# A change to a kernel

A Trainium2 kernel in raw Bass. Each change is traced through the code before it is run; then its result is given, and at the end why.

## The inputs

From the reference program:

~~~python
D_MODEL = 1024
BATCH = 1
SEQ = 256
DEPTH = 2
N_HEADS = 8
HEAD_DIM = 64
V_HEAD_DIM = 2 * HEAD_DIM
ATTN_QK_W = N_HEADS * 2 * HEAD_DIM
ATTN_V_W = N_HEADS * V_HEAD_DIM
Q_BLOCK = 128
CONV_W = 1024
CONV_K = 3
NUM_BUCKETS = 32
MAX_DISTANCE = 128
FF_DENSE = 2816
N_EXPERTS = 8
TOP_K = 2
FF_EXPERT = 3584
RMS_EPS = 1e-6
IN_W = 2 * ATTN_QK_W + ATTN_V_W + 3 * CONV_W + 2 * D_MODEL
N_DENSE_LAYERS = (DEPTH + 1) // 2
N_MOE_LAYERS = DEPTH // 2
kernel_name = "hybrid_diffattn_shortconv_moe_trunk"
_drawn_inputs = setup_inputs
def setup_inputs(seed: int = 0) -> dict:
    key = jax.random.key(seed)
    ks = jax.random.split(key, 17)
    f32 = jnp.float32
    nrm = lambda k, shape, s: (jax.random.normal(k, shape, f32) * s)
    x = jax.random.normal(ks[0], (BATCH, SEQ, D_MODEL), f32)
    rel_bias = nrm(ks[1], (NUM_BUCKETS, N_HEADS), 0.5)
    mix_norm_g = 1.0 + nrm(ks[2], (DEPTH, D_MODEL), 0.02)
    w_in = nrm(ks[3], (DEPTH, D_MODEL, IN_W), D_MODEL ** -0.5)
    lam_qk = nrm(ks[4], (DEPTH, 4, HEAD_DIM), 0.1)
    subln_g = 1.0 + nrm(ks[5], (DEPTH, V_HEAD_DIM), 0.02)
    conv_w = nrm(ks[6], (DEPTH, CONV_K, CONV_W), CONV_K ** -0.5)
    w_o_attn = nrm(ks[7], (DEPTH, ATTN_V_W, D_MODEL), ATTN_V_W ** -0.5)
    w_o_conv = nrm(ks[8], (DEPTH, CONV_W, D_MODEL), CONV_W ** -0.5)
    w_o = nrm(ks[9], (DEPTH, D_MODEL, D_MODEL), D_MODEL ** -0.5)
    ffn_norm_g = 1.0 + nrm(ks[10], (DEPTH, D_MODEL), 0.02)
    dense_w_gate_up = nrm(ks[11], (N_DENSE_LAYERS, D_MODEL, 2 * FF_DENSE), D_MODEL ** -0.5)
    dense_w_down = nrm(ks[12], (N_DENSE_LAYERS, FF_DENSE, D_MODEL), FF_DENSE ** -0.5)
    router_w = nrm(ks[13], (N_MOE_LAYERS, D_MODEL, N_EXPERTS), D_MODEL ** -0.5)
    expert_w_gate_up = nrm(ks[14], (N_MOE_LAYERS, N_EXPERTS, D_MODEL, 2 * FF_EXPERT), D_MODEL ** -0.5)
    expert_w_down = nrm(ks[15], (N_MOE_LAYERS, N_EXPERTS, FF_EXPERT, D_MODEL), FF_EXPERT ** -0.5)
    final_norm_g = 1.0 + nrm(ks[16], (D_MODEL,), 0.02)
    return {"x": x, "rel_bias": rel_bias, "mix_norm_g": mix_norm_g, "w_in": w_in,
            "lam_qk": lam_qk, "subln_g": subln_g, "conv_w": conv_w,
            "w_o_attn": w_o_attn, "w_o_conv": w_o_conv, "w_o": w_o,
            "ffn_norm_g": ffn_norm_g, "dense_w_gate_up": dense_w_gate_up,
            "dense_w_down": dense_w_down, "router_w": router_w,
            "expert_w_gate_up": expert_w_gate_up, "expert_w_down": expert_w_down,
            "final_norm_g": final_norm_g}
def setup_inputs(seed=0):
    import zlib
    import numpy as np
    out = dict(_drawn_inputs(seed))
    spreads = {}
    factors = {}
    for name, (base, spread) in spreads.items():
        noise = np.random.default_rng([zlib.crc32(name.encode()), seed]).standard_normal(out[name].shape)
        drawn = base * np.exp(spread * noise) if base else spread * noise
        out[name] = __import__('jax').numpy.asarray(drawn.astype(out[name].dtype))
    for name, factor in factors.items():
        out[name] = (out[name] * factor).astype(out[name].dtype)
    return out
~~~

## The kernel

This version passes the check below. Parts that the changes do not touch are left out, as marked.

~~~python
import math
from contextlib import ExitStack
import concourse.bass as bass
from concourse import mybir
P = 128
F32 = mybir.dt.float32
F32R = mybir.dt.float32r
I32 = mybir.dt.int32
ALU = mybir.AluOpType
ACT = mybir.ActivationFunctionType
AX = mybir.AxisListType.X
D = 1024
SEQ = 256
TT = SEQ // P
KC = D // P
HEADS = 8
HD = 64
NBUCKETS = 32
EPS = 1e-6
DEPTH = 2
FF = 2816
FE = 3584
EXPERTS = 8
CHUNK = 512
HALF = 2048
RAW = 6
SPLIT = 3
FFW = 256
FSTEPS = FF // FFW
MSTEPS = FE // CHUNK
SLOTS = 4
COLS = EXPERTS + SLOTS
# ... lines 33 to 38 stand in the diff
BLOCK_HALVES = 6 * MSTEPS
CYCLES = BLOCK_HALVES // RAW
MIX0 = (0, MIX_HALVES + DENSE_HALVES)
DENSE0 = MIX_HALVES
MOE0 = 2 * MIX_HALVES + DENSE_HALVES
UNIT = [("q", 0), ("k", 0), ("v", 0), ("q", 1), ("k", 1), ("v", 1), ("ch", 0), ("cc", 0), ("cb", 0),
        ("ch", 1), ("cc", 1), ("cb", 1), ("ga", 0), ("ga", 1), ("gc", 0), ("gc", 1),
        ("conv", 0), ("conv", 1), ("attn", 0), ("attn", 1), ("wo", 0), ("wo", 1)]
UNITS = len(UNIT)
W_IN_COL = {"q": 0, "k": D, "v": 2 * D, "ch": 3 * D, "cb": 4 * D, "cc": 5 * D, "ga": 6 * D, "gc": 7 * D}
S_CONV, S_ATTN, S_WO = (2 * UNIT.index((kind, 0)) for kind in ("conv", "attn", "wo"))
def unit_of(s):
    return (s // 2, s % 2) if s < S_WO else (UNITS - 2 + s % 2, (s - S_WO) // 2)
def last_half(u):
    return 2 * u + 1 if u < UNITS - 2 else MIX_HALVES - UNITS + u
def mixer_jobs():
    jobs = {s: [] for s in range(MIX_HALVES + 1)}
    for h in range(HEADS):
        a = 8 + 3 * h
        jobs[a].append(("scores", h))
        jobs[a + 2].append(("turn_w", h))
        jobs[a + 3].append(("values", h))
        jobs[a + 6].append(("turn_a", h))
    for s in jobs:
        jobs[s].sort(key=lambda j: ["scores", "turn_a", "values", "turn_w"].index(j[0]))
    for s, job in {2: ("turn_qk", 0), 4: ("turn_qk", 1), 9: ("turn_qk", 2), 10: ("turn_qk", 3),
                   16: ("turn_u", 0), 19: ("turn_b", 0), 22: ("turn_u", 1), 25: ("turn_b", 1),
                   38: ("turn_m", 0), 40: ("turn_m", 1)}.items():
        jobs[s].append(job)
    return jobs
JOBS = mixer_jobs()
JOB_BANKS = {"scores": (4, 5), "turn_w": (6,), "values": (7,), "turn_a": (6,),
             "turn_qk": (4, 5), "turn_u": (4, 5), "turn_b": (4, 5), "turn_m": (6, 7)}
# ... lines 72 to 84 left out
ACT_ROWS = {(layer, u): 2 * (6 * layer + i + 1) for layer in range(DEPTH) for i, u in enumerate(ROW_UNITS)}
# ... lines 86 to 90 left out
def build(nc, x, rel_bias, mix_norm_g, lam_qk, subln_g, conv_w, ffn_norm_g, router_w, final_norm_g,
          mix_slabs, dense_slabs, expert_slabs, bucket_of, out):
    lines = nc.dram_tensor("bias_lines", (HEADS, P, LINE), F32, kind="Internal").ap()
    with ExitStack() as ctx:
# ... lines 95 to 102 left out
        hT = sb("hT", [P, 2, KC * SEQ], F32R)
        aT_hi = sb("aT_hi", [P, KC * SEQ], F32R)
        aT_lo = sb("aT_lo", [P, KC * SEQ], F32R)
        cT_hi = sb("cT_hi", [P, KC * SEQ], F32R)
        cT_lo = sb("cT_lo", [P, KC * SEQ], F32R)
        rows = sb("rows", [P, TT * CHUNK])
        part = sb("part", [P, TT * CHUNK])
        prob = sb("prob", [P, 2, LINE])
        wgt = sb("wgt", [P, LINE])
        wgtT = sb("wgtT", [P, LINE])
        arow = sb("arow", [P, TT, P])
        squares = sb("squares", [P, TT, P])
        with ExitStack() as trunk:
            def shared(name, shape):
                return trunk.enter_context(nc.sbuf_tensor(name, shape, F32))
            q_buf = shared("q_buf", [P, KC * SEQ])
            k_buf = shared("k_buf", [P, KC * SEQ])
            v_buf = shared("v_buf", [P, KC * SEQ])
            bias = shared("bias", [P, HEADS, LINE])
            uT = shared("uT", [P, 4, SEQ + 2])
            yT = shared("yT", [P, KC * P])
# ... lines 124 to 127 left out
        before = sb("before", [P, P])
# ... lines 129 to 131 left out
        relb = sb("relb", [64, HEADS])
        gsub = sb("gsub", [P, DEPTH, P])
        conv_rows = sb("conv_rows", [DEPTH * 3 * KC, P])
        convT = sb("convT", [P, DEPTH, 3, KC])
        lam4 = sb("lam4", [P, 2, DEPTH])
        neg_lam = sb("neg_lam", [P, DEPTH])
# ... lines 138 to 146 left out
        rtr = sb("rtr", [P, KC * EXPERTS])
        rtr_parts = sb("rtr_parts", [P, KC, 2, EXPERTS], F32R)
# ... lines 149 to 151 left out
        earlier = sb("earlier", [P, EXPERTS, EXPERTS])
# ... lines 153 to 158 left out
        gap = sb("gap", [P, TT])
        places = sb("places", [P, 3, EXPERTS])
        key = sb("key", [P, EXPERTS])
        order_of = sb("order_of", [P, EXPERTS])
        narrow = sb("narrow", [P, EXPERTS])
        cap = sb("cap", [P, EXPERTS])
        over = sb("over", [P, EXPERTS])
        count_a = sb("count_a", [P, EXPERTS])
        count_b = sb("count_b", [P, EXPERTS])
        col_of = sb("col_of", [P, 2 * EXPERTS])
        within = sb("within", [P, TT, EXPERTS])
        gates = sb("gates", [P, TT, EXPERTS])
        src = sb("src", [P, 6, 2 * EXPERTS])
        seats = sb("seats", [P, 2 * TT + 1, COLS])
        seat = sb("seat", [P, 2 * TT + 1])
        ctl = sb("ctl", [P, 1 + COLS])
        ctl_i = sb("ctl_i", [P, 1 + COLS], I32)
        gate = sb("gate", [P, 1])
        bank = [ctx.enter_context(nc.psum_tensor(f"bank{b}", [P, CHUNK], F32)) for b in range(8)]
        def k_tok(buf):
            return buf[:, :].rearrange("p (k t) -> p k t", t=SEQ)
        def tok_d(buf):
            return buf[:, :].rearrange("p (t d) -> p t d", t=TT)
        def tok_c(buf):
            return buf[:, :].rearrange("p (t c) -> p t c", t=TT)
        def quad(ap):
            return ap.rearrange("p (c n) -> p c n", n=P)
        hT_hi, hT_lo = hT[:, 0, :], hT[:, 1, :]
        hrow, merged = tok_d(q_buf), tok_d(k_buf)
        qT, kT = k_tok(q_buf), k_tok(k_buf)
        v_rows, sig_conv = tok_d(v_buf), tok_d(k_buf)
        sig_attn = (tok_c(part), tok_c(rows))
# ... lines 191 to 197 stand in the diff
        ffT_hi, ffT_lo = cT_hi[:, 0:CHUNK], cT_lo[:, 0:CHUNK]
        y_hi, y_lo = cT_hi[:, CHUNK:CHUNK + D], cT_lo[:, CHUNK:CHUNK + D]
        pick_r = cT_hi[:, 1536:1792].rearrange("p (t j) -> p t j", t=TT)
        spread_r = cT_hi[:, 1792:2048].rearrange("p (t j) -> p t j", t=TT)
        pick = prob[:, 0, 0:256].rearrange("p (t j) -> p t j", t=TT)
        xg_hi, xg_lo = hT_hi[:, 0:D], hT_lo[:, 0:D]
        hr_hi, hr_lo = tok_d(aT_hi), tok_d(aT_lo)
        ff_hi, ff_lo = (ffT_hi, zero_r[:, :]), (ffT_lo, cT_lo[:, CHUNK + D:2 * CHUNK + D])
        ff_two = [hi.rearrange("p (j s) -> p j s", s=P) for hi in ff_hi]
        xg_two = xg_hi.rearrange("p (k s) -> p k s", s=P)
        xg_lo_k = xg_lo.rearrange("p (k s) -> p k s", s=P)
        gate_raw, up_raw = part[:, 0:CHUNK], part[:, CHUNK:2 * CHUNK]
        silu_T, prod_T = rows[:, 0:SEQ], rows[:, SEQ:2 * SEQ]
        upper, iota_x, fold = wgt[:, 0:P], wgt[:, P:2 * P], wgt[:, 2 * P:2 * P + NARROW]
        col_no = squares[:, :, :].rearrange("p t e -> p (t e)")[:, 0:COLS * 2 * EXPERTS].rearrange(
            "p (c e) -> p c e", c=COLS)
        wins, draws = beats[:, 0, :, :], ties[:, 0, :, :]
        terms = wgtT[:, 0:2 * COLS * 2 * EXPERTS].rearrange("p (r c e) -> p r c e", r=2, c=COLS)
        x_in = [sem(f"x_in{t}") for t in range(TT)]
        relb_in, bucket_in, lam_in, sub_in, conv_in, rtr_in, gain_in = (
            sem(n) for n in ("relb_in", "bucket_in", "lam_in", "sub_in", "conv_in", "rtr_in", "gain_in"))
        line_out, bias_in, out_sent = sem("line_out"), sem("bias_in"), sem("out_sent")
        landed = [sem(f"landed{i}") for i in range(RAW)]
        early_in = {MOE0 + i: sem(f"early_in{i}") for i in (3, 4)}
        hi_ready, lo_ready, half_used = sem("hi_ready"), sem("lo_ready"), sem("half_used")
        bank_full = {b: sem(f"bank_full{b}") for b in (4, 5, 6, 7)}
        const_ready = sem("const_ready")
        conv_ps, conv_sb = sem("conv_ps"), sem("conv_sb")
        sum_ps = sem("sum_ps")
        line_ps, line_sb, relb_ready = sem("line_ps"), sem("line_sb"), sem("relb_ready")
        gsub_ready, scaled = sem("gsub_ready"), sem("scaled")
        lam_sums, lam_exp = sem("lam_sums"), sem("lam_exp")
# ... lines 230 to 257 left out
        early_raw = {MOE0 + 3: v_buf[:, :], MOE0 + 4: bias_flat[:, 0:HALF]}
        moe_hi = {0: w_hi[:, 0, :], 1: w_hi[:, 1, :], 2: w_hi[:, 2, :], 3: e_k[:, :],
                  4: hT[:, :, KC * P:2 * KC * P], 5: e_q[:, :]}
# ... lines 261 to 272 left out
        def load_half(sp, n, src, cyc=0, slot_free=False):
# ... lines 274 to 280 left out
        def hi_slot_free(act, n, cyc, opening):
# ... lines 282 to 284 left out
            elif opening and n == MOE0 + 2:
                job_in_bank(act, DEPTH - 1, ("turn_m", 1), 7)
# ... lines 287 to 294 left out
        def split_hi(act, n, cyc=0):
# ... lines 296 to 301 left out
            if n >= MOE0 and n % RAW == 4:
                act.activation(hi_slot(n), in_pair(raw_of(n, early)),
                               ACT.Copy).then_inc(hi_ready, 1)
            else:
                act.activation(hi_slot(n), raw_of(n, early), ACT.Copy).then_inc(hi_ready, 1)
# ... lines 307 to 336 left out
        def job_out(eng, layer, job):
            kind, i = job
            head, both = HEADS * layer + i, 2 * layer + i
# ... lines 340 to 347 left out
            elif kind == "turn_qk":
                eng.wait_ge(qk_ready, 2 * (4 * layer + i) + 2)
            elif kind == "turn_u":
                eng.wait_ge(uT_ready, 2 * both + 2)
            elif kind == "turn_b":
                eng.wait_ge(c_ready, 2 * both + 2)
            else:
                eng.wait_ge(mT_lo_ready, 2 * both + 2)
        def job_in_bank(eng, layer, job, b):
            eng.wait_ge(bank_full[b], BANK_USES[b] * layer + BANK_AT[job, b])
        def rows_turned(eng, layer, s):
            past = [j for t in range(s) for j in JOBS[t] if j[0] in TURNS_OF_ROWS]
            if past:
                job_in_bank(eng, layer, past[-1], 5)
        def mixer_source(layer, s):
            return mix_slabs[layer, s]
        def bank_quads(b):
            return bank[b][:, :].rearrange("p (c n) -> p c n", n=P)
        block = ctx.enter_context(nc.Block())
        @block.sync
        def _(sp):
            for t in range(TT):
                sp.dma_start(X[:, t, :], x[0, P * t:P * t + P, :]).then_inc(x_in[t], 16)
            sp.dma_start(gain, mix_norm_g[0].partition_broadcast(P)).then_inc(gain_in, 16)
            load_half(sp, 0, mixer_source(0, 0))
            load_half(sp, 1, mixer_source(0, 1))
            sp.dma_start(relb[0:NBUCKETS, :], rel_bias).then_inc(relb_in, 16)
            sp.dma_start(bucket, bucket_of).then_inc(bucket_in, 16)
            sp.dma_start(conv_rows[:, :], conv_w.rearrange("l w (c p) -> (l w c) p", p=P)).then_inc(conv_in, 16)
            load_half(sp, 2, mixer_source(0, 2))
            sp.dma_start(lam_flat, lam_qk.rearrange("l i d -> (l i d)").partition_broadcast(P)).then_inc(lam_in, 16)
            sp.dma_start(gsub[:, :, :].rearrange("p l e -> p (l e)"),
# ... lines 380 to 386 stand in the diff
                                     ap=[[LINE - 1, P], [P * LINE, HEADS], [1, n]])).then_inc(bias_in, 16)
            for s in range(RAW + 2, MIX_HALVES):
                load_half(sp, s, mixer_source(0, s))
            n = DENSE0
            for hf in range(2):
                load_half(sp, n + hf, dense_slabs[hf])
            with sp.Fori(0, (FSTEPS - 1) // 2) as it:
                for i in range(2):
                    m = 2 * it + 1 + i
                    for hf in range(2):
                        load_half(sp, n + 2 + 3 * i + hf, one(dense_slabs, 3 * m + hf), it)
                    load_half(sp, n + 4 + 3 * i, one(dense_slabs, 3 * m - 1), it)
            load_half(sp, n + DENSE_HALVES - 1, dense_slabs[DENSE_HALVES - 1])
            for s in range(MIX_HALVES):
                load_half(sp, MIX0[1] + s, mixer_source(1, s))
            def stream_expert(e, b, opening=False):
                def gate_up(i, m):
                    return one(expert_slabs, BLOCK_HALVES * e + 6 * m + i)
                def down_rows(i, m):
                    return one(expert_slabs, BLOCK_HALVES * e + 6 * m + 4 + i)
                def load_step(m, cyc):
                    for i in range(4):
                        load_half(sp, MOE0 + 8 + i, gate_up(i, m), cyc)
                    for i in range(2):
                        load_half(sp, MOE0 + 12 + i, down_rows(i, m - 2), cyc)
                for i in range(3):
                    load_half(sp, MOE0 + i, gate_up(i, 0), CYCLES * b)
                if opening:
                    job_in_bank(sp, 1, ("values", HEADS - 1), 7)
                    load_early(sp, MOE0 + 3, gate_up(3, 0))
                    sp.wait_ge(biased, DEPTH * HEADS)
                    load_early(sp, MOE0 + 4, gate_up(0, 1))
# ... lines 419 to 446 left out
        def _(pool):
# ... lines 448 to 474 left out
            def head_norm(head):
# ... lines 476 to 487 left out
                for t in range(TT):
                    pool.wait_ge(scaled, 2 * head + t + 1)
                    pool.tensor_tensor(arow[:, t, :], arow[:, t, :], gsub[:, head // HEADS, :],
                                       ALU.mult).then_inc(arow_ready, 1)
            for layer in range(DEPTH):
                if layer == 0:
                    pool.wait_ge(gsub_ready, 1)
                for h in range(HEADS):
                    head_norm(HEADS * layer + h)
                norm_split(2 * layer + 1)
            job_in_bank(pool, DEPTH - 1, ("turn_w", HEADS - 1), 6)
# ... lines 499 to 509 left out
            theirs, own = key[:, :].unsqueeze(1).to_broadcast(square), key[:, :].unsqueeze(2).to_broadcast(square)
# ... lines 511 to 533 left out
            chain(pool.tensor_tensor(b[:, :], b[:, :], n_over.to_broadcast([P, EXPERTS]), ALU.mult))
            chain(pool.tensor_scalar(order_of[:, :], order_of[:, :], 2.0, None, ALU.mult))
            chain(pool.tensor_tensor(b[:, :], b[:, :], order_of[:, :], ALU.add))
            chain(pool.tensor_scalar(order_of[:, :], narrow[:, :], float(EXPERTS - 1), None, ALU.mult))
            chain(pool.tensor_tensor(col_of[:, 0:EXPERTS], b[:, :], order_of[:, :], ALU.subtract))
            chain(pool.tensor_tensor(col_no[:, :, :], col_no[:, :, :],
                                     col_of[:, :].unsqueeze(1).to_broadcast([P, COLS, 2 * EXPERTS]), ALU.subtract))
            chain(pool.tensor_scalar(col_no[:, :, :], col_no[:, :, :], 0.0, None, ALU.is_equal))
            pool.wait_ge(gates_ready, 1)
            chain(pool.tensor_scalar(src[:, 5, 0:EXPERTS], narrow[:, :], float(-NARROW), None, ALU.mult))
            for h in range(2):
                chain(pool.tensor_copy(src[:, 3:5, EXPERTS * h:EXPERTS * (h + 1)], gates[:, :, :]))
            each = [P, TT, EXPERTS]
            main, rest = src[:, 1:3, 0:EXPERTS], src[:, 1:3, EXPERTS:2 * EXPERTS]
            chain(pool.tensor_tensor(rest, places[:, 0:2, :], cap[:, :].unsqueeze(1).to_broadcast(each), ALU.subtract))
            chain(pool.tensor_scalar(within[:, :, :], rest, 0.0, None, ALU.is_lt))
            chain(pool.tensor_tensor(within[:, :, :], within[:, :, :], mask[:, :, :], ALU.mult))
            chain(pool.tensor_scalar(main, places[:, 0:2, :], 1.0, None, ALU.add))
            chain(pool.tensor_tensor(main, main, within[:, :, :], ALU.mult))
            chain(pool.tensor_tensor(within[:, :, :], mask[:, :, :], within[:, :, :], ALU.subtract))
            chain(pool.tensor_scalar(rest, rest, 1.0, None, ALU.add))
            chain(pool.tensor_tensor(rest, rest, within[:, :, :], ALU.mult))
            for r in (0, 2, 4):
                for c in range(COLS):
                    chain(pool.tensor_tensor(terms[:, :, c, :], src[:, r:r + 2, :],
                                             col_no[:, c:c + 1, :].to_broadcast([P, 2, 2 * EXPERTS]), ALU.mult))
                for n in (8, 4, 2, 1):
                    chain(pool.tensor_tensor(terms[:, :, :, 0:n], terms[:, :, :, 0:n], terms[:, :, :, n:2 * n], ALU.add))
                if r:
                    chain(pool.tensor_copy(seats[:, r - 1:r + 1, 1:COLS], terms[:, :, 1:COLS, 0]))
                else:
                    chain(pool.tensor_copy(ctl[:, 1:1 + COLS], terms[:, 0, :, 0]))
                    chain(pool.tensor_copy(seats[:, 0:1, 1:COLS], terms[:, 1:2, 1:COLS, 0]))
            pool.tensor_copy(ctl_i[:, :], ctl[:, :]).then_inc(route_ready, 1)
# ... lines 568 to 584 stand in the diff
                if q == 0:
                    act.wait_ge(x_in[t], 16)
                elif t == 0:
                    act.wait_ge(hrow_ready, 2 * q)
                if q:
                    act.wait_ge(x_new, X_ADDS[q] - 2 * (TT - 1 - t))
                if q or t:
                    act.wait_ge(ss_ready, 2 * q + t)
                act.activation(part[:, :], X[:, t, :], ACT.Square,
                               accum_out=ssq[:, t:t + 1]).then_inc(ss_ready, 1)
            def norm_hi(q, t):
                for g in range(2):
                    act.wait_ge(norm_ps, 4 * q + 2 * t + g + 1)
                    act.activation(k_tok(hT_hi)[:, 4 * g:4 * g + 4, P * t:P * t + P],
                                   bank_quads(NORM_BANK[q] + 2 * t + g), ACT.Copy).then_inc(hT_hi_ready, 1)
            def norm(q):
                if q == 2:
                    split_hi(act, NORM_AT[q] + 1)
                norm_sums(q, 0)
                if q == 0:
                    norm_sums(q, 1)
                    split_hi(act, 0)
                    norm_hi(q, 0)
                    split_hi(act, 1)
                elif q == 2:
                    norm_hi(q, 0)
                    norm_sums(q, 1)
                else:
                    split_hi(act, NORM_AT[q] + 1)
                    norm_hi(q, 0)
                    norm_sums(q, 1)
                norm_hi(q, 1)
            def next_gain(q, source):
# ... lines 618 to 620 left out
            def mixer(layer):
                n0 = MIX0[layer]
                for s in range(MIX_HALVES + 1):
                    if s < MIX_HALVES - 1:
                        split_hi(act, n0 + s + 2)
                    if s == 38 and layer == 1:
                        act.wait_ge(rtr_in, 16)
                        act.activation(rtr_parts[:, :, 0, :], rtr[:, :].rearrange("p (k e) -> p k e", e=EXPERTS),
                                       ACT.Copy).then_inc(rtr_hi_ready, 1)
# ... lines 630 to 637 left out
                    for kind, i in JOBS[s - 1] if s else []:
                        if kind == "scores":
                            act.wait_ge(biased, HEADS * layer + i + 1)
                            for t, c0, c1 in ((0, 0, P), (1, P, LINE)):
                                for m in range(2):
                                    act.activation(prob[:, m, c0:c1], prob[:, m, c0:c1], ACT.Exp,
                                                   bias=nmax[:, 2 * t + m:2 * t + m + 1],
                                                   accum_out=psum_row[:, 2 * t + m:2 * t + m + 1]).then_inc(exp_ready, 1)
                    for u in range(UNITS):
# ... lines 647 to 654 left out
                        if kind in ("q", "k", "cb"):
                            rows_turned(act, layer, s)
                            for t in range(TT):
                                act.activation(tok_c(rows)[:, t], banks[t][:, :], ACT.Copy,
                                               scale=HD ** -0.5 if kind == "q" else 1.0).then_inc(act_rows, 1)
                        if kind == "v":
                            for t in range(TT):
                                act.activation(v_rows[:, t, CHUNK * i:CHUNK * (i + 1)], banks[t][:, :],
                                               ACT.Copy).then_inc(v_ready, 1)
                        if kind == "ch":
                            for t in range(TT):
                                act.activation(tok_c(part)[:, t], banks[t][:, :], ACT.Copy).then_inc(ch_ready, 1)
# ... lines 667 to 671 left out
                        if kind == "gc":
                            if i == 0:
                                job_in_bank(act, layer, ("scores", HEADS - 1), 5)
# ... lines 675 to 677 left out
                    for kind, i in JOBS[s - 1] if s else []:
                        def full(b):
                            job_in_bank(act, layer, (kind, i), b)
                        if kind == "turn_w":
                            full(6)
                            if i or layer:
                                pl, ph = (layer, i - 1) if i else (layer - 1, HEADS - 1)
                                job_in_bank(act, pl, ("values", ph), 7)
                            act.activation(wgtT[:, :], bank[6][:, 0:LINE], ACT.Copy).then_inc(wgtT_ready, 1)
                        if kind == "values":
                            full(7)
                            if i or layer:
                                pl, ph = (layer, i - 1) if i else (layer - 1, HEADS - 1)
# ... lines 691 to 694 left out
                            act.activation(arow[:, :, :].rearrange("p t e -> p (t e)"), bank[7][:, 0:SEQ],
                                           ACT.Copy).then_inc(o_out, 1)
                        if kind == "turn_a":
                            full(6)
                            act.activation(k_tok(aT_hi)[:, i, :], bank[6][:, 0:SEQ], ACT.Copy).then_inc(aT_hi_ready, 1)
                        if kind == "turn_qk":
                            buf = kT if i % 2 else qT
                            for t in range(TT):
                                full(4 + t)
                                act.activation(buf[:, 4 * (i // 2):4 * (i // 2) + 4, P * t:P * t + P],
                                               bank_quads(4 + t), ACT.Copy).then_inc(qk_ready, 1)
                        if kind == "turn_u":
                            if i or layer:
                                act.wait_ge(yT_ready, 4 * (2 * layer + i))
                            for t in range(TT):
                                full(4 + t)
                                act.activation(uT[:, :, 2 + P * t:2 + P * t + P], bank_quads(4 + t),
                                               ACT.Copy).then_inc(uT_ready, 1)
# ... lines 713 to 715 left out
                            for c in range(4):
                                act.activation(yTv[:, c, :], uT[:, c, 2:2 + SEQ], ACT.Copy,
                                               scale=convT[:, layer, 2, 4 * i + c:4 * i + c + 1]).then_inc(tap_ready, 1)
                        if kind == "turn_b":
                            act.wait_ge(c_ready, 2 * (2 * layer + i) + 2)
                            act.activation(k_tok(cT_hi)[:, 4 * i:4 * i + 4, :], yTv, ACT.Copy).then_inc(cT_hi_ready, 1)
                        if kind == "turn_m":
                            for t in range(TT):
                                full(6 + t)
                                act.activation(k_tok(hT_hi)[:, 4 * i:4 * i + 4, P * t:P * t + P], bank_quads(6 + t),
                                               ACT.Copy).then_inc(mT_hi_ready, 1)
            def dense():
# ... lines 728 to 731 left out
                def turn_hi(m):
                    act.wait_ge(d_turn, m + 1)
                    act.activation(ffT_hi, bank[2][:, :], ACT.Copy).then_inc(d_hi, 1)
# ... lines 735 to 750 left out
            def experts():
                act.wait_ge(hrow_ready, 8)
                for t in range(TT):
                    act.activation(hr_hi[:, t, :], hrow[:, t, :], ACT.Copy).then_inc(hr_hi_ready, 1)
# ... lines 755 to 758 left out
                act.activation(places[:, :, :].rearrange("p a e -> p (a e)"), bank[5][:, 0:3 * EXPERTS],
                               ACT.Copy).then_inc(places_out, 1)
                split_hi(act, MOE0 + 3)
                def gathered(g, i, two=False):
                    act.wait_ge(gather_ps, 4 * g + i + 1)
                    b, lo = (6, 0) if i == 0 else (3, NARROW)
                    if two:
                        act.activation(xg_two[:, 0:4, lo:lo + NARROW], bank_quads(b)[:, :, lo:lo + NARROW],
                                       ACT.Copy).then_inc(xg_act, 1)
                    else:
                        act.activation((xg_hi if i == 0 else xg_lo)[:, 0:CHUNK], bank[b][:, :],
                                       ACT.Copy).then_inc(xg_act, 1)
                def take_y(b):
                    act.wait_ge(half_used, MOE0 + BLOCK_HALVES * b)
                    act.wait_ge(spread_ready, 2 * b)
                    for hf in range(2):
                        act.activation(y_hi[:, CHUNK * hf:CHUNK * (hf + 1)], bank[4 + hf][:, :], ACT.Copy,
# ... lines 776 to 780 left out
                def turn_hi(b, m, par):
                    act.wait_ge(e_turn, MSTEPS * b + m + 1)
                    act.activation(ff_hi[par], bank[2][:, :], ACT.Copy).then_inc(e_hi, 1)
                def take_gate(b, m, at):
# ... lines 785 to 787 left out
                    act.activation(gate_raw, bank[0][:, :], ACT.Copy).then_inc(e_silu, 1)
                def take_up(at):
                    act.wait_ge(half_used, at)
                    act.activation(up_raw, bank[1][:, :], ACT.Copy).then_inc(e_rows, 1)
# ... lines 792 to 794 left out
                def fold_hi(i2, m, par):
                    act.wait_ge(f_prod, MSTEPS * i2 + m + 1)
                    act.activation(ff_two[par][:, :, 0:NARROW], prod_T.rearrange("p (j s) -> p j s", s=NARROW),
                                   ACT.Copy).then_inc(e_hi, 1)
                def spread_out(b):
                    act.wait_ge(spread_ps, b + 1)
                    act.activation(spread_r, bank[7][:, 0:SEQ].rearrange("p (t j) -> p t j", t=TT),
                                   ACT.Copy).then_inc(spread_ready, 1)
                    act.activation(gate[:, :], bank[7][:, SEQ:SEQ + 1], ACT.Copy).then_inc(spread_ready, 1)
# ... lines 804 to 922 left out
        def _(dve):
# ... lines 924 to 975 left out
            def mixer(layer):
                n0 = MIX0[layer]
                for s in range(MIX_HALVES + 1):
# ... lines 979 to 985 left out
                    for kind, i in jobs:
                        if kind == "scores":
                            for m in range(2):
# ... lines 989 to 991 left out
                                chain(dve.tensor_tensor(prob[:, m, :], bank[4 + m][:, 0:LINE], bias[:, i, :],
                                                        ALU.add))
                            chain(dve.tensor_reduce(nmax[:, 0:2], prob[:, :, 0:P], AX, ALU.max, negate=True))
                            dve.tensor_reduce(nmax[:, 2:4], prob[:, :, P:LINE], AX, ALU.max,
# ... lines 996 to 1032 left out
                    for kind, i in jobs:
                        head = HEADS * layer + i
                        if kind == "scores":
# ... lines 1036 to 1039 left out
                            if head:
                                pl, ph = (layer, i - 1) if i else (layer - 1, HEADS - 1)
                                job_in_bank(dve, pl, ("turn_w", ph), 6)
                            for t, c0, c1 in ((0, 0, P), (1, P, LINE)):
# ... lines 1044 to 1047 left out
                            for t, c0, c1 in ((0, 0, P), (1, P, LINE)):
# ... lines 1049 to 1056 left out
                        if kind == "turn_u":
                            dve.wait_ge(uT_ready, 2 * (2 * layer + i) + 2)
                            dve.wait_ge(conv_sb, 1)
                            dve.wait_ge(tap_ready, 4 * (2 * layer + i) + 4)
                            for tap in (1, 0):
                                for c in range(4):
                                    w = convT[:, layer, tap, 4 * i + c:4 * i + c + 1]
# ... lines 1064 to 1111 left out
            def route():
# ... lines 1113 to 1118 left out
                row, col = logits[:, :, :].unsqueeze(2).to_broadcast(square), logits[:, :, :].unsqueeze(3).to_broadcast(square)
# ... lines 1120 to 1122 left out
                chain(dve.tensor_tensor(ties[:, :, :, :], ties[:, :, :, :],
                                        earlier[:, :, :].unsqueeze(1).to_broadcast(square), ALU.mult))
# ... lines 1125 to 1155 left out
                chain(dve.tensor_tensor(picked[:, :, :, :], chosen[:, :, :, :],
                                        top[:, :, :].unsqueeze(3).to_broadcast(both), ALU.mult))
# ... lines 1158 to 1163 left out
            def experts():
# ... lines 1165 to 1181 left out
                def gathered(g, i, two=False):
                    dve.wait_ge(gather_ps, 4 * g + i + 1)
                    b, lo = (7, 0) if i == 1 else (6, NARROW)
                    if two:
                        dve.tensor_copy(xg_two[:, 4:KC, lo:lo + NARROW],
# ... lines 1187 to 1309 left out
                for i in (4, 5):
                    split_lo(dve, MOE0 + i)
                wide_block(0, opening=True, next_narrow=True)
                dve.wait_ge(route_ready, 1)
                last = dve.value_load(ctl_i[0:1, 0:1], min_val=EXPERTS - 1, max_val=EXPERTS - 1 + SLOTS)
                with dve.Fori(0, 2) as i:
                    narrow_block(2 * i + 1, i)
                    wide_block(2 * i + 2, next_narrow=True)
                narrow_block(5, 2)
                with dve.Fori(6, last) as b:
                    wide_block(b)
                narrow_block(last, 3, closing=True)
                blocks = last + 1
                take_y(blocks)
                for i in range(4):
                    add_scattered(blocks, i)
            def constants():
                dve.wait_ge(lam_in, 16)
                for i in range(2):
                    chain(dve.tensor_tensor(lamq[:, :, 2 * i, :], lamq[:, :, 2 * i, :], lamq[:, :, 2 * i + 1, :], ALU.mult))
                    chain(dve.tensor_reduce(lam4[:, i, :], lamq[:, :, 2 * i, :], AX, ALU.add))
                dve.sem_inc(lam_sums, 1)
                dve.wait_ge(sub_in, 16)
                for l in range(DEPTH):
                    chain(dve.tensor_scalar(gsub[:, l, :], gsub[:, l, :], 1.0 - lambda_init(l), None, ALU.mult))
                dve.sem_inc(gsub_ready, 1)
            def lambdas():
                dve.wait_ge(lam_exp, 1)
                chain(dve.tensor_tensor(neg_lam[:, :], lam4[:, 1, :], lam4[:, 0, :], ALU.subtract))
                for l in range(DEPTH):
                    chain(dve.tensor_scalar(neg_lam[:, l:l + 1], neg_lam[:, l:l + 1], lambda_init(l), None, ALU.subtract))
            chain(dve.memset(zero_r[:, :].bitcast(F32), 0.0))
# ... lines 1342 to 1348 stand in the diff
            dve.sem_inc(d_lo, 1)
            dense()
            norm(2)
            mixer(1)
            norm(3)
            experts()
            dve.wait_ge(ss_ready, 2 * 4 + TT)
            y = rsqrt_of(ssq[:, 0:TT], 1.0 / D, slice(0, TT))
            dve.wait_ge(gain_in, 16 * 5)
            for t in range(TT):
                dve.scalar_tensor_tensor(out=hrow[:, t, :], in0=X[:, t, :], scalar=y[:, t:t + 1], in1=last_gain[:, :],
                                         op0=ALU.mult, op1=ALU.mult).then_inc(hrow_ready, 1)
        @block.tensor
        def _(pe):
            def bias_lines():
                n = DEPTH * 3 * KC
                pe.wait_ge(conv_in, 16)
# ... lines 1366 to 1378 stand in the diff
                    for c in range(4):
                        k = 4 * g + c
                        ins = pe.transpose(bank[NORM_BANK[q] + 2 * t + g][:, P * c:P * c + P], hrow[:, t, P * k:P * k + P], ident[:, :])
                    ins.then_inc(norm_ps, 1)
            def mixer(layer):
                n0 = MIX0[layer]
                def half(s, tiles, chunks=range(4)):
                    u, hf = unit_of(s)
                    hi, lo = {"conv": (k_tok(cT_hi), k_tok(cT_lo)),
                              "attn": (k_tok(aT_hi), k_tok(aT_lo))}.get(UNIT[u][0], (k_tok(hT_hi), k_tok(hT_lo)))
                    pe.wait_ge(lo_ready, n0 + s + 1)
                    for t in tiles:
                        for c in chunks:
                            k = 4 * hf + c
                            whi, wlo = half_parts(n0 + s, 4, c)
                            ins = product(pe, bank[2 * (u % 2) + t][:, :], hi[:, k, P * t:P * t + P],
                                          lo[:, k, P * t:P * t + P], whi, wlo, k == 0, k == KC - 1)
                    return ins
                norm_turn(2 * layer, 0)
                for s in range(MIX_HALVES):
                    u, hf = unit_of(s)
                    if hf == 0 and u >= 2:
                        unit_out(pe, layer, u - 2)
                    if s == S_CONV:
                        pe.wait_ge(cT_lo_ready, 2 * (layer + 1))
                    if s in (S_ATTN, S_ATTN + 1):
                        pe.wait_ge(aT_lo_ready, HEADS * layer + HEADS // 2 * (hf + 1))
                    if s in (S_WO, S_WO + 2):
                        pe.wait_ge(mT_lo_ready, 4 * layer + 2 * (hf + 1))
                    if s in (0, MIX_HALVES - 2):
                        continue
                    if s in (1, MIX_HALVES - 1):
                        for t in range(TT):
                            if s == 1:
                                pe.wait_ge(hT_lo_ready, 4 * 2 * layer + 2 * (t + 1))
                            half(s - 1, (t,))
                            if s == 1 and t == 0:
                                half(s, (t,), (0, 1))
                                norm_turn(2 * layer, 1)
                                ins = half(s, (t,), (2, 3))
                            else:
                                ins = half(s, (t,))
                            if s > 1 and t == 0:
                                ins.then_inc(sum_ps, 1)
                        ins.then_inc(half_used, 2)
                    else:
                        half(s, range(TT)).then_inc(half_used, 1)
                    if s == 1 and layer == 0:
                        bias_lines()
                    for job in JOBS[s]:
                        kind, i = job
                        for b in JOB_BANKS[kind]:
                            if JOB_BEFORE[job, b]:
                                job_out(pe, layer, JOB_BEFORE[job, b])
# ... lines 1433 to 1439 stand in the diff
                                pe.wait_ge(dve_rows, 2 * (2 * layer + i) + 2)
                            else:
                                source = ROW_UNITS[i if kind == "turn_qk" else 4 + i]
                                pe.wait_ge(act_rows, ACT_ROWS[layer, source])
                            for t in range(TT):
                                for c in range(4):
                                    ins = pe.transpose(bank[4 + t][:, P * c:P * c + P],
                                                       tok_c(rows)[:, t, P * c:P * c + P], ident[:, :])
                                ins.then_inc(bank_full[4 + t], 1)
                        if kind == "turn_m":
                            pe.wait_ge(merged_ready, 2 * (2 * layer + i) + 2)
                            for t in range(TT):
                                for c in range(4):
                                    k = 4 * i + c
                                    ins = pe.transpose(bank[6 + t][:, P * c:P * c + P],
                                                       merged[:, t, P * k:P * k + P], ident[:, :])
                                ins.then_inc(bank_full[6 + t], 1)
                        if kind == "scores":
                            pe.wait_ge(qk_ready, 8 * layer + (4 if i < 4 else 8))
                            for m in range(2):
                                r = slice(HD * m, HD * m + HD)
                                pe.matmul(bank[4 + m][:, 0:P], qT[r, i, 0:P], kT[r, i, 0:P], start=True, stop=True)
                                pe.matmul(bank[4 + m][:, P:LINE], qT[r, i, P:SEQ], kT[r, i, 0:SEQ],
                                          start=True, stop=True).then_inc(bank_full[4 + m], 1)
                        if kind == "turn_w":
                            pe.wait_ge(wgt_ready, 2 * head + 2)
                            for c in range(3):
                                ins = pe.transpose(bank[6][:, P * c:P * c + P], wgt[:, P * c:P * c + P], ident[:, :])
                            ins.then_inc(bank_full[6], 1)
                        if kind == "values":
                            pe.wait_ge(wgtT_ready, head + 1)
                            pe.wait_ge(v_ready, 4 * layer + (2 if i < 4 else 4))
# ... lines 1472 to 1474 left out
                            pe.matmul(bank[7][:, P:2 * P], wgtT[:, 2 * P:LINE], v_rows[:, 1, e], start=False,
# ... lines 1476 to 1481 left out
            def dense():
                n0 = DENSE0
                hi, lo = k_tok(hT_hi), k_tok(hT_lo)
                def tile_half(n, hf, t):
                    for c in range(4):
                        k = 4 * hf + c
                        whi, wlo = half_parts(n + hf, 4, c)
                        ins = product(pe, bank[t][:, :], hi[:, k, P * t:P * t + P],
                                      lo[:, k, P * t:P * t + P], whi, wlo, k == 0, k == KC - 1)
# ... lines 1491 to 1540 left out
            def experts():
                pe.wait_ge(rtr_lo_ready, 1)
                hi, lo = k_tok(hT_hi), k_tok(hT_lo)
                for t in range(TT):
                    norm_turn(3, t)
                    pe.wait_ge(hT_lo_ready, 12 + 2 * (t + 1))
                    for k in range(KC):
# ... lines 1548 to 1551 left out
                        ins = pe.matmul(bank[t][:, 0:EXPERTS], lo[:, k, at], rtr_parts[:, k, 0, :],
                                        start=False, stop=k == KC - 1, skip_group_check=True)
# ... lines 1554 to 1572 left out
                def up_half(n, cyc, b, hf, two=False):
                    pe.wait_ge(lo_ready, n + hf + 1 + RAW * cyc)
                    for c in range(4):
# ... lines 1576 to 1578 left out
                        if two:
                            ins = both_parts(bank[b][:, :], xg_two[:, k, :], whi, wlo, k == 0, k == KC - 1)
                        else:
                            ins = product(pe, bank[b][:, :], xg_hi[:, at], xg_lo[:, at], whi, wlo, k == 0, k == KC - 1)
# ... lines 1583 to 1706 left out
def bucket_lines():
    import numpy as np
    dist = SEQ - 1 - np.arange(LINE)
    exact = NBUCKETS // 2
    d = np.maximum(dist, 1).astype(np.float32)
    large = exact + (np.log(d / np.float32(exact)) / np.float32(math.log(128 / exact))
                     * np.float32(NBUCKETS - exact)).astype(np.int32)
    bucket = np.where(dist < exact, dist, np.minimum(large, NBUCKETS - 1))
    bucket = np.where(dist < 0, NBUCKETS, bucket)
    return (np.arange(NBUCKETS + 1)[:, None] == bucket[None, :]).astype(np.float32)
# ... lines 1717 to 1722 left out
    both = np.concatenate([w[:, c0:c0 + n], w[:, ff + c0:ff + c0 + n]], axis=1)
# ... lines 1724 to 1726 left out
def weight_slabs(w_in, w_o_attn, w_o_conv, w_o, dense_w_gate_up, dense_w_down, expert_w_gate_up, expert_w_down):
    import numpy as np
    mix = np.empty((DEPTH, MIX_HALVES, P, HALF), np.float32)
    for layer in range(DEPTH):
# ... lines 1731 to 1770 left out
~~~

## The check

Each version is built for the chip and then run in the instruction-level simulator with its race detector on. The run must end, and the outputs must be finite and agree with the reference within bounds. A version can fail by a data race, a semaphore race, a deadlock, NaN or inf, wrong values, a read of memory that it has not written, or a refusal by the build. The simulator fills memory that was never written with NaN and refuses most reads of bytes that still belong to an earlier tile.

## Change 1, to the kernel above

~~~diff
--- before.py
+++ after.py
@@ -33,6 +33,7 @@
 WIDE = EXPERTS // 2
 NARROW = P // 2
 LINE = 384
+COPIES = P // HEADS
 BIG = 1e30
 MIX_HALVES = 44
 DENSE_HALVES = 3 * FSTEPS
@@ -191,7 +192,7 @@
         bias_flat = bias[:, :, :].rearrange("p h j -> p (h j)")
         gain = yT[:, :]
         yTv = yT[:, :].rearrange("p (c t) -> p c t", t=SEQ)
-        relb_bc = v_buf[0:64, 0:HEADS * P].rearrange("b (h p) -> b h p", p=P)
+        relb_bc = v_buf[0:64, 0:P].rearrange("b (h r) -> b h r", r=COPIES)
         bucket = prob[0:NBUCKETS + 1, 0, :]
         lam_flat = k_buf[:, 0:DEPTH * 4 * HD]
         lamq = lam_flat.rearrange("p (l i d) -> p l i d", l=DEPTH, i=4)
@@ -380,7 +381,7 @@
                          subln_g.rearrange("l e -> (l e)").partition_broadcast(P)).then_inc(sub_in, 16)
             for s in range(3, RAW + 2):
                 load_half(sp, s, mixer_source(0, s))
-            sp.wait_ge(line_out, 16 * 2)
+            sp.wait_ge(line_out, 16)
             for c0, j0, n in ((0, SEQ - 1, P), (P, SEQ - 1 - P, 2 * P)):
                 sp.dma_start(bias[:, :, c0:c0 + n],
                              bass.AP(tensor=lines.tensor, offset=j0,
@@ -568,17 +569,14 @@
         @block.scalar
         def _(act):
             def bias_lines():
-                for h in range(HEADS):
-                    act.wait_ge(line_ps, h + 1)
-                    act.activation(bias[:, h, :], bank[4 + h % 4][:, 0:LINE], ACT.Copy).then_inc(line_sb, 1)
-                    if h == 0:
-                        act.wait_ge(conv_ps, 1)
-                        act.activation(convT[:, :, :, :].rearrange("p l w c -> p (l w c)"),
-                                       bank[4][:, LINE:LINE + DEPTH * 3 * KC], ACT.Copy).then_inc(conv_sb, 1)
-                    if h % 4 == 3:
-                        act.wait_ge(line_sb, h + 1)
-                        act.dma_start(lines[h - 3:h + 1].rearrange("h p j -> p h j"),
-                                      bias[:, h - 3:h + 1, :]).then_inc(line_out, 16)
+                act.wait_ge(conv_ps, 1)
+                act.activation(convT[:, :, :, :].rearrange("p l w c -> p (l w c)"),
+                               bank[4][:, LINE:LINE + DEPTH * 3 * KC], ACT.Copy).then_inc(conv_sb, 1)
+                act.wait_ge(line_ps, 1)
+                act.activation(bias[:, 0, :], bank[5][:, 0:LINE], ACT.Copy).then_inc(line_sb, 1)
+                act.wait_ge(line_sb, 1)
+                act.dma_start(lines.rearrange("h (r c) j -> (h r) c j", r=COPIES),
+                              bias[:, 0, :].unsqueeze(1).to_broadcast([P, P // COPIES, LINE])).then_inc(line_out, 16)
                 act.wait_ge(lam_sums, 1)
                 act.activation(lam4[:, :, :], lam4[:, :, :], ACT.Exp).then_inc(lam_exp, 1)
             def norm_sums(q, t):
@@ -1342,7 +1340,7 @@
             chain(dve.memset(relb[NBUCKETS:64, :], -BIG))
             norm(0)
             dve.wait_ge(relb_in, 16)
-            dve.tensor_copy(relb_bc, relb[:, :].unsqueeze(2).to_broadcast([64, HEADS, P])).then_inc(relb_ready, 1)
+            dve.tensor_copy(relb_bc, relb[:, :].unsqueeze(2).to_broadcast([64, HEADS, COPIES])).then_inc(relb_ready, 1)
             mixer(0)
             norm(1)
             dve.sem_inc(d_rows, 1)
@@ -1366,13 +1364,8 @@
                 pe.transpose(bank[4][:, LINE:LINE + n], conv_rows[:, :], ident[0:n, 0:n]).then_inc(conv_ps, 1)
                 pe.wait_ge(bucket_in, 16)
                 pe.wait_ge(relb_ready, 1)
-                for h in range(HEADS):
-                    if h >= 4:
-                        pe.wait_ge(line_sb, h - 3)
-                    if h == 4:
-                        pe.wait_ge(conv_sb, 1)
-                    pe.matmul(bank[4 + h % 4][:, 0:LINE], relb_bc[0:NBUCKETS + 1, h, :], bucket,
-                              start=True, stop=True).then_inc(line_ps, 1)
+                pe.matmul(bank[5][:, 0:LINE], v_buf[0:NBUCKETS + 1, 0:P], bucket,
+                          start=True, stop=True).then_inc(line_ps, 1)
             def norm_turn(q, t):
                 pe.wait_ge(hrow_ready, 2 * q + t + 1)
                 for g in range(2):
@@ -1433,7 +1426,8 @@
                             elif layer:
                                 job_out(pe, layer - 1, LAST_JOB[b])
                             else:
-                                pe.wait_ge(line_sb, HEADS)
+                                pe.wait_ge(conv_sb, 1)
+                                pe.wait_ge(line_sb, 1)
                         head = HEADS * layer + i
                         if kind in ("turn_qk", "turn_u", "turn_b"):
                             if kind == "turn_u":
~~~

### Trace

1. The diff in order.
   - `COPIES = P // HEADS` = 16.
   - `relb_bc` becomes `v_buf[0:64, 0:P]` viewed as [64, 8, 16]; it was [64, 8, 128].
   - Sync waits for `line_out` at 16 instead of 32.
   - ACT `bias_lines` copies the conv weights from bank 4 first, then one [128, 384] block from bank 5 into `bias[:, 0, :]`, then issues one DMA into `lines`. `line_sb` ends at 1, not 8.
   - DVE's broadcast copy shrinks to [64, 8, 16].
   - PE issues one matmul into bank 5, `line_ps` total 1, and loses its waits on `line_sb` and `conv_sb`.
   - The first layer-0 job in each bank waits for `conv_sb` 1 and `line_sb` 1 instead of `line_sb` 8.

2. Does the stationary operand hold the right bytes under its second name? `rearrange("b (h r) -> b h r", r=COPIES)` puts head h, copy r at column 16h + r. DVE writes `relb[b, h]` there for b = 0..63. The matmul reads `v_buf[0:NBUCKETS + 1, 0:P]`, rows 0..32 and columns 0..127, all inside that write. Rows 0..31 come from the `relb_in` DMA. Row 32 comes from the `-BIG` memset, which precedes the copy under `chain`. PE waits for `relb_ready` 1, raised by the copy itself. Nothing unwritten is read.

3. Is the matmul legal and of the right shape? The contraction is 33, the stationary side 128 columns, the moving side `bucket` 33 by 384, and the output [128, 384] fp32 is 1536 bytes of a 2048-byte bank. Output partition 16h + r is the line of head h: partitions 0..15 head 0, 48..63 head 3, 112..127 head 7. Each value is the same one-hot product as before, so its arithmetic is unchanged. `start=True` makes it overwrite bank 5.

4. Does the store put those lines where the load expects them? `lines` is (8, 128, 384). Under `"h (r c) j -> (h r) c j"` with r = 16, c is 8; r steps 8 * 384 = 3072 elements and h steps 49152 = 16 * 3072, so (h r) merges to one step. Source partition 16h + r repeats eight times through `to_broadcast([P, 8, LINE])` and lands in rows 8r..8r+7 of head h. Partition 0 fills head 0 rows 0..7; partition 55 fills head 3 rows 56..63; partition 127 fills head 7 rows 120..127. All 1024 rows are written once each.

5. Is that DMA allowed? The repeat is on the source; the Trainium skill's DMA page says a source may repeat, while a destination should name each element once, which holds here. The SBUF partition stays in dim 0. With 1536-byte runs, 128 * 8 = 1024 descriptors are 64 per engine plus the completion, far below 65,535. Both outer dims are 128.

6. The bias load then reads flat offset h * 49152 + 383p + j0 + c. For p = 0, j0 = 255 it covers columns 255..382 of row 0. For p = 127 it covers 128..255 of row 127. With j0 = 127, p = 0 gives 127..382 and p = 127 gives 0..255. Every access is in its row, and the two loads cover all 384 columns of every head in `bias`. Heads 1..7 of `bias`, no longer filled by ACT, are therefore written before use behind `bias_in`.

7. Can the load overwrite `bias[:, 0, :]` while the store still reads it? Sync waits `line_out` 16. Only one DMA now increments it, so 16 is its full count: both the write of `lines` and the read of `bias` are over. The old 32 would have hung; it was changed. ACT issues the store after `act.wait_ge(line_sb, 1)`, met by the very copy into `bias[:, 0, :]`.

8. Bank traffic. `norm_turn(0, t)` writes four banks from `NORM_BANK[0]`, a value left out. If those are 4..7, `bias_lines` runs after s == 1, past `hT_lo_ready` 2 and 4, which gate evacuation of the normalised halves; and the entry wait order there is not touched. Afterwards the conv transpose fills bank 4 columns 384..431 and the matmul fills bank 5. ACT may read bank 4 while PE writes bank 5, but these are different banks, so no collision arises.

9. The removed waits protected reuse of banks 4..7 by heads 4..7 and the conv columns in bank 4. That reuse is gone. The next writers are jobs: s = 2 is `turn_qk` 0 into banks 4 and 5. With no earlier job in layer 0 the branch is now `pe.wait_ge(conv_sb, 1)` and `pe.wait_ge(line_sb, 1)`, raised by ACT's reads of bank 4 and bank 5. Since ACT now copies conv first, is either wait too weak? Each names its own reader, so both banks are free. Banks 6 and 7 carry no line data any more.

10. Does ACT still see `convT` complete before using it as `scale` in `turn_u`? The copy precedes it in program order, which alone is not enough for data. However PE's first job in bank 4 waits for `conv_sb` 1 before any `bank_full[4]`, and ACT takes `full(4)` before the taps. DVE has its own `conv_sb` wait.

11. Later overwrites of the matmul's operands: ACT writes `v_rows` over `v_buf` after `act.wait_ge(line_ps, 1)`, provided `bias_lines` precedes unit v on that queue; the call site is left out and unaltered. `prob`, holding `bucket`, is rewritten by DVE in `scores`; its `bank_full` signal comes from later PE matmuls, and PE matmuls complete in order.

12. Deadlock: PE goes `conv_in`, transpose, `bucket_in`, `relb_ready`, matmul with no wait on ACT between. ACT goes `conv_ps`, `line_ps`, `line_sb`, store, `lam_sums`. DVE's `relb_ready` follows `norm(0)`, whose ACT part precedes the mixer. No cycle forms. A leftover wait for `line_sb` above 1 would hang; the printed waits all ask for 1, and the left-out lines cannot be judged.

13. The riskiest new access is the broadcast store of `bias[:, 0, :]`, closed by `act.wait_ge(line_sb, 1)` before it, `sp.wait_ge(line_out, 16)` after it, and the layout count in step 4. The bank reuse is closed by the two new PE waits. No fault has been found, so the forecast is that the version should pass.

Verdict before the run: it passes the check (chance of passing: 91 in 100).

### Result

The version passed the check. It also gave the right result on a Trainium2 chip.

## Why change 1 passed

A near version failed with a data race:

~~~text
PsumBankConflict: PSUM bank conflict (core 0): Activation READ(bank4) and the earlier PE WRITE(bank4) both use PSUM bank 4, partitions 0-31, and nothing orders them: the earlier instruction is PE instruction #66 and engine Activation is only synchronized with PE instructions through #65.
Prior Instruction I-6592 :  PE Matmult wait:S[relb_ready]>=1 out=[dt.float32@bank4_set:[[512, 128], [1, 384]]] in=[dt.float32@prob_set:[[768, 33], [1, 384]], dt.float32@v_buf_set:[[2048, 33], [1, 128]]] start_tensor_calc=True stop_tensor_calc=True tile_size=(64, 128) tile_position=(0, 0)  update:S[line_ps]++1
[cut]
~~~

From that version to this one:

~~~diff
--- before.py
+++ after.py
@@ -574,5 +574,5 @@
                                bank[4][:, LINE:LINE + DEPTH * 3 * KC], ACT.Copy).then_inc(conv_sb, 1)
                 act.wait_ge(line_ps, 1)
-                act.activation(bias[:, 0, :], bank[4][:, 0:LINE], ACT.Copy).then_inc(line_sb, 1)
+                act.activation(bias[:, 0, :], bank[5][:, 0:LINE], ACT.Copy).then_inc(line_sb, 1)
                 act.wait_ge(line_sb, 1)
                 act.dma_start(lines.rearrange("h (r c) j -> (h r) c j", r=COPIES),
@@ -1365,5 +1365,5 @@
                 pe.wait_ge(bucket_in, 16)
                 pe.wait_ge(relb_ready, 1)
-                pe.matmul(bank[4][:, 0:LINE], v_buf[0:NBUCKETS + 1, 0:P], bucket,
+                pe.matmul(bank[5][:, 0:LINE], v_buf[0:NBUCKETS + 1, 0:P], bucket,
                           start=True, stop=True).then_inc(line_ps, 1)
             def norm_turn(q, t):
~~~

The change moves ACT's `convT` copy ahead of its first `line_ps` wait, and PE has no `pe.wait_ge(conv_sb, 1)` between the conv transpose and the line matmul; the old one stood only before head 4's matmul. ACT's `convT` copy waits only for `conv_ps` 1, so nothing orders it against the matmul. This version keeps them apart by bank: the transpose writes `bank[4][:, LINE:LINE + n]`, while the matmul writes `bank[5][:, 0:LINE]` and ACT takes it from there after `act.wait_ge(line_ps, 1)`.

The near version used bank 4 for the matmul. Its message shows PE instruction #66 writing bank 4 and raising `line_ps`, with ACT synchronized only through #65. The message does not print the ACT instruction; likely it is the `convT` copy, with #65 the transpose that meets `conv_ps`. Columns 384..431 and 0..383 are disjoint, but the Trainium skill's PSUM page says that a TensorE write and a ScalarE read collide per bank and quadrant, not per address.

In the kernel before the change, the second user of bank 4 was head 4, and PE waited for `conv_sb` first. Head 0's matmul was ordered before the copy, because ACT's `act.wait_ge(line_ps, h + 1)` at h = 0 stood ahead of the copy. Later reuse is closed by `pe.wait_ge(conv_sb, 1)` and `pe.wait_ge(line_sb, 1)` before the first layer-0 jobs. The near version on a chip: not run.

The trace in hindsight. The forecast was right. Step 8 decided it: "ACT may read bank 4 while PE writes bank 5, but these are different banks". Step 9 adds that the two new waits free banks 4 and 5 for `turn_qk` 0 at s = 2. Recounted, the 48 conv columns are 384..431, the merged (h r) step is 3072, h stepping 16 * 3072 = 49152, and the row-127 loads cover 128..255 and 0..255. Step 8 left the value of `NORM_BANK[0]` open, step 11 rested on a call site left out, and step 12 on unprinted `line_sb` waits. The pass shows no fault from these in that run.

To carry over. When a loop over several PSUM banks is collapsed to one matmul and its waits go with it, check that the new target bank is not one that another engine still reads for an earlier result, even in other columns.
